# A change to a kernel

A Trainium2 kernel in Tile. Each change is traced through the code before it is run; then its result is given, and at the end why.

## The inputs

From the reference program:

~~~python
D_MODEL = 1024
BATCH = 1
SEQ = 256
DEPTH = 1
D_MIX = D_MODEL
MLSTM_HEADS = 4
MLSTM_DQK = D_MODEL // 16
MLSTM_DV = D_MODEL // 8
GDN_HEADS = 4
GDN_DK = D_MODEL // 8
GDN_DV = D_MODEL // 8
CONV_K = 4
CHUNK = 64
GATE_SOFTCAP = 15.0
ML_QK = MLSTM_HEADS * MLSTM_DQK
ML_V = MLSTM_HEADS * MLSTM_DV
GD_QK = GDN_HEADS * GDN_DK
GD_V = GDN_HEADS * GDN_DV
SPLIT_SIZES = (ML_QK, ML_QK, ML_V, ML_V, MLSTM_HEADS, MLSTM_HEADS,
               GD_QK, GD_QK, GD_V, GD_V, GDN_HEADS, GDN_HEADS)
SPLIT_OFFSETS = tuple(int(o) for o in np.cumsum(SPLIT_SIZES)[:-1])
D_IN_PROJ = int(sum(SPLIT_SIZES))
N_MEM = 256
XA_HEADS = 4
XA_DH = D_MODEL // XA_HEADS
N_EXPERTS = 32
TOP_K = 4
D_EXPERT = D_MODEL
SWIGLU_LIMIT = 7.0
SWIGLU_ALPHA = 1.702
MOE_BLOCK = 256
DEEPNORM_ALPHA = (2.0 * DEPTH) ** 0.25
DEEPNORM_BETA = (8.0 * DEPTH) ** -0.25
LN_EPS = 1e-5
NORM_EPS = 1e-6
kernel_name = 'hybrid_mlstm_gdn_memxattn_moe_deepnorm'
~~~

The reference program's inputs, by name, type and shape:

~~~text
x: float32 [1, 256, 1024]
mem: float32 [1, 256, 1024]
w_in: float32 [1, 1024, 3600]
mlstm_b_i: float32 [1, 4]
mlstm_b_f: float32 [1, 4]
mlstm_norm_w: float32 [1, 512]
gdn_conv_w: float32 [1, 4, 1536]
gdn_a_log: float32 [1, 4]
gdn_dt_bias: float32 [1, 4]
gdn_norm_w: float32 [1, 128]
w_out: float32 [1, 1024, 1024]
ln1_g: float32 [1, 1024]
ln1_b: float32 [1, 1024]
xa_wq: float32 [1, 1024, 1024]
xa_wk: float32 [1, 1024, 1024]
xa_wv: float32 [1, 1024, 1024]
xa_wo: float32 [1, 1024, 1024]
ln2_g: float32 [1, 1024]
ln2_b: float32 [1, 1024]
router_w: float32 [1, 1024, 32]
router_b: float32 [1, 32]
exp_w_gu: float32 [1, 32, 1024, 2048]
exp_b_gu: float32 [1, 32, 2048]
exp_w_down: float32 [1, 32, 1024, 1024]
exp_b_down: float32 [1, 32, 1024]
ln3_g: float32 [1, 1024]
ln3_b: float32 [1, 1024]
~~~

## The kernel

This version passes the check below. Parts that the changes do not touch are left out, as marked.

~~~python
import math
from contextlib import ExitStack
import concourse.bass as bass
import concourse.tile as tile
from concourse import mybir
from concourse.masks import make_identity
from concourse._compat import with_exitstack
F32 = mybir.dt.float32
F32R = mybir.dt.float32r
BF16 = mybir.dt.bfloat16
I32 = mybir.dt.int32
U32 = mybir.dt.uint32
AF = mybir.ActivationFunctionType
ALU = mybir.AluOpType
AX = mybir.AxisListType
P = 128
D = 1024
KT = 8
T = 256
NH = 4
NE = 32
SLOTS = 64
ALPHA = 2.0 ** 0.25
LN_EPS = 1e-5
NORM_EPS = 1e-6
BIG = 1.0e30
OFF = 10000.0
RSQRT_MAGIC = 1597463007.0
C_MLQ, C_MLK, C_MLV, C_MLO = 0, 256, 512, 1024
C_IF, C_GQ, C_GK, C_GV, C_GZ, C_BA = 1536, 1544, 2056, 2568, 3080, 3592
RINGS = (6, 5, 6)
@with_exitstack
def kernel_body(
# ... lines 34 to 36 left out
    gdn_norm_w, w_out, ln1_g, ln1_b, xa_wq, xa_wk, xa_wv, xa_wo, ln2_g, ln2_b,
    router_w, router_b, exp_w_gu, exp_b_gu, exp_w_down, exp_b_down, ln3_g, ln3_b,
    out,
    dbg=None,
    n_experts=NE,
    slots=SLOTS,
):
    nc = tc.nc
    dbg = dbg or {}
    cst = ctx.enter_context(tc.tile_pool(name="cst", bufs=1, side="left"))
    psp = ctx.enter_context(tc.tile_pool(name="psp", bufs=8, space=bass.MemoryType.PSUM))
    def psum(name):
        return psp.tile([P, 512], F32, tag="ps", name=name)
    def tap(name, ap, sl):
        if name in dbg:
            nc.sync.dma_start(dbg[name][sl], ap)
    ident = cst.tile([P, P], F32, tag="ident", name="ident")
    make_identity(nc, ident)
    rings = [ctx.enter_context(tc.tile_pool(name="ring0", bufs=RINGS[0], side="left"))]
    def chunk(name, r=0):
        return rings[r].tile([P, 2048], F32, tag=f"w{r}", name=name)
    com = ctx.enter_context(tc.tile_pool(name="com", bufs=1, side="left"))
    cw_s = ExitStack()
    cw = cw_s.enter_context(tc.tile_pool(name="cw", bufs=1, side="left"))
    mix_s = ExitStack()
    mix = mix_s.enter_context(tc.tile_pool(name="mix", bufs=1, side="right"))
    def ct(shape, tag, dtype=F32, name=None, bufs=None):
        return com.tile(shape, dtype, tag=tag, name=name or tag, bufs=bufs)
    def wt(shape, tag, dtype=F32, name=None, bufs=None):
        return cw.tile(shape, dtype, tag=tag, name=name or tag, bufs=bufs)
    def ft(shape, tag, dtype=F32, name=None, bufs=None):
        return mix.tile(shape, dtype, tag=tag, name=name or tag, bufs=bufs)
    x_sb = [ct([P, D], f"x{c}") for c in range(2)]
    for c in range(2):
        nc.sync.dma_start(x_sb[c], x[0, c * P:(c + 1) * P, :])
    gst = ft([P, KT, 16], "gst")
    nc.scalar.dma_start(gst[:, :, 0:8], w_in[0, :, C_IF:C_IF + 8].rearrange("(k p) c -> p k c", p=P))
    nc.scalar.dma_start(gst[:, :, 8:16], w_in[0, :, C_BA:C_BA + 8].rearrange("(k p) c -> p k c", p=P))
# ... lines 75 to 84 left out
    gnw = ft([P, P], "gnw")
    nc.scalar.dma_start(gnw, gdn_norm_w.to_broadcast([P, P]))
    mnw = ft([P, 512], "mnw")
    nc.scalar.dma_start(mnw, mlstm_norm_w.to_broadcast([P, 512]))
    def w_block(src, c0, name):
        tv = chunk(name).rearrange("p (k c) -> p k c", k=KT)
        nc.sync.dma_start(tv, src[0, :, c0:c0 + 256].rearrange("(k p) c -> p k c", p=P))
        return tv
    def split_block(tv):
        his, los = [], []
        for hf in range(2):
            hi = wt([P, 4, 256], "whi", F32R, bufs=3)
            lo = wt([P, 4, 256], "wlo", F32R, bufs=3)
            nc.scalar.activation(hi, tv[:, hf * 4:hf * 4 + 4, :], AF.Copy)
            nc.vector.tensor_sub(lo, tv[:, hf * 4:hf * 4 + 4, :], hi)
            his.append(hi)
            los.append(lo)
        return (lambda k, a, b: his[k // 4][:, k % 4, a:b]), (lambda k, a, b: los[k // 4][:, k % 4, a:b])
    def mm3(o, lh, ll, rh, rl, first, last):
        nc.tensor.matmul(o, lh, rh, start=first, stop=False)
        nc.tensor.matmul(o, lh, rl, start=False, stop=False)
        nc.tensor.matmul(o, ll, rh, start=False, stop=last)
    def proj_feat(o, wsp, j, xs):
        wh, wl = wsp
        for k in range(KT):
            mm3(o, wh(k, j * P, j * P + P), wl(k, j * P, j * P + P),
                xs[0][:, k, :], xs[1][:, k, :], k == 0, k == KT - 1)
    def proj_tok(o, wsp, c, xs):
        wh, wl = wsp
        for k in range(KT):
            mm3(o, xs[0][:, k, c * P:c * P + P], xs[1][:, k, c * P:c * P + P],
                wh(k, 0, 256), wl(k, 0, 256), k == 0, k == KT - 1)
    def transpose_split(src, c, xs):
        for q in range(2):
            ps = psum("ps_tr")
            pv = ps.rearrange("p (k t) -> p k t", k=4)
            for i in range(4):
                k = q * 4 + i
                nc.tensor.transpose(pv[:, i, :], src[:, k * P:k * P + P], ident)
            nc.scalar.activation(xs[0][:, q * 4:q * 4 + 4, c * P:c * P + P], pv, AF.Copy)
            nc.vector.tensor_sub(xs[1][:, q * 4:q * 4 + 4, c * P:c * P + P], pv,
                                 xs[0][:, q * 4:q * 4 + 4, c * P:c * P + P])
    def xs_pair(tag="xt"):
        return (ct([P, KT, T], tag + "h", F32R), ct([P, KT, T], tag + "l", F32R))
    def rsqrt(o, a, t):
        nc.vector.tensor_scalar(t.bitcast(I32), a.bitcast(I32), 1, None, ALU.logical_shift_right)
        nc.vector.tensor_scalar(o.bitcast(I32), t.bitcast(I32), -1.0, RSQRT_MAGIC, ALU.mult, ALU.add)
        for _ in range(3):
            nc.vector.tensor_tensor(t, o, o, ALU.mult)
            nc.vector.tensor_tensor(t, t, a, ALU.mult)
            nc.vector.tensor_scalar(t, t, -0.5, 1.5, ALU.mult, ALU.add)
            nc.vector.tensor_tensor(o, o, t, ALU.mult)
    def v4(a):
        return a.rearrange("p (h s) -> p h s", h=NH)
    def bc4(m):
        return m.unsqueeze(1).to_broadcast([P, NH, P])
    xs = xs_pair()
    for c in range(2):
        transpose_split(x_sb[c], c, xs)
    gpad = wt([P, KT, P], "whi", F32, "gpad", bufs=3)
    nc.gpsimd.memset(gpad, 0.0)
    for (dst, s) in ((0, 4), (32, 12), (64, 0), (96, 8)):
        nc.gpsimd.tensor_copy(gpad[:, :, dst:dst + 4], gst[:, :, s:s + 4])
    gph = wt([P, KT, P], "whi", F32R, "gph", bufs=3)
    gpl = wt([P, KT, P], "wlo", F32R, "gpl", bufs=3)
    nc.scalar.activation(gph, gpad, AF.Copy)
    nc.vector.tensor_sub(gpl, gpad, gph)
    ps_cv = psum("ps_cv")
    nc.tensor.transpose(ps_cv[:, 0:48], cvr, ident[0:48, 0:48])
    convw = ft([P, 4, 12], "convw")
    nc.vector.tensor_scalar(convw.rearrange("p j b -> p (j b)"), ps_cv[:, 0:48], 0.5, None, ALU.mult)
    ps_g = psum("ps_g")
    for k in range(KT):
        mm3(ps_g[:, 0:T], gph[:, k, :], gpl[:, k, :], xs[0][:, k, :], xs[1][:, k, :], k == 0, k == KT - 1)
    b15 = ft([P, 1], "b15")
    nc.vector.tensor_scalar(b15, bcol, 1.0 / 15.0, None, ALU.mult)
# ... lines 161 to 169 left out
    RA = ft([64, T], "RA")
    RD = ft([64, T], "RD")
    RB = ft([32, T], "RB")
    RC = ft([64, P], "RC")
# ... lines 174 to 187 left out
    nc.vector.tensor_tensor(r_t, r_t, r_e, ALU.subtract)
    nc.vector.scalar_tensor_tensor(r_t, r_f, 0.0, r_t, ALU.max, ALU.add)
    nc.vector.tensor_scalar(r_t, r_t, sgn, None, ALU.mult)
    cum = ft([64, T], "cum")
# ... lines 192 to 196 left out
    nc.vector.scalar_tensor_tensor(RA[0:32], r_i, 15.0, cum[0:32], ALU.mult, ALU.subtract)
    nc.vector.tensor_tensor_scan(RD[0:32, 0:P], ones_r[0:32], RA[0:32, 0:P], 0.0, ALU.mult, ALU.max)
    cmi = ft([32, 1], "cmi")
    nc.vector.tensor_tensor(cmi, RD[0:32, P - 1:P], cum[0:32, P - 1:P], ALU.add)
    nc.vector.tensor_tensor_scan(RD[0:32, P:T], ones_r[0:32], RA[0:32, P:T], cmi, ALU.mult, ALU.max)
    nc.vector.tensor_tensor(RB, RD[0:32], cum[0:32], ALU.add)
    nc.vector.tensor_scalar(RC[0:32], RA[0:32, 0:P], cum[0:32, P - 1:P], None, ALU.add)
    ps_c = psum("ps_c")
    for c in range(2):
        cs = slice(c * P, c * P + P)
        nc.tensor.transpose(ps_c[:, c * 160:c * 160 + 64], RA[:, cs], ident[0:64, 0:64])
        nc.tensor.transpose(ps_c[:, c * 160 + 64:c * 160 + 128], RD[:, cs], ident[0:64, 0:64])
        nc.tensor.transpose(ps_c[:, c * 160 + 128:c * 160 + 160], RB[:, cs], ident[0:32, 0:32])
    nc.tensor.transpose(ps_c[:, 320:384], RC, ident[0:64, 0:64])
    gc = ft([P, 384], "gcols")
    nc.vector.tensor_copy(gc, ps_c[:, 0:384])
# ... lines 213 to 223 left out
    nc.scalar.activation(eg1, gcum_c[1], AF.Exp)
    ti = ft([P, P], "r_f", I32, "ti")
    si = ft([P, P], "r_w", I32, "si")
    nc.gpsimd.iota(ti, pattern=[[0, P]], base=0, channel_multiplier=1)
    nc.gpsimd.iota(si, pattern=[[1, P]], base=0, channel_multiplier=0)
# ... lines 229 to 233 left out
    for lv in range(7):
        b = float(2 ** lv)
        m = ft([P, P], f"mask{lv}")
        nc.vector.tensor_scalar(m, xf, b, None, ALU.is_ge)
# ... lines 238 to 252 left out
    def conv_silu(ps, blk, o):
        y = ft([P, T], "cv_y", bufs=2)
        s = ft([P, T], "cv_s", bufs=2)
        nc.vector.tensor_scalar(y, ps, convw[:, 3, blk:blk + 1], None, ALU.mult)
        for sh in range(1, 4):
            nc.vector.scalar_tensor_tensor(y[:, sh:T], ps[:, 0:T - sh], convw[:, 3 - sh, blk:blk + 1], y[:, sh:T],
                                           ALU.mult, ALU.add)
        nc.scalar.activation(s, y, AF.Tanh)
        nc.vector.scalar_tensor_tensor(o, s, 1.0, y, ALU.add, ALU.mult)
    ps_q2 = None
    for (c0, blk0, kind) in ((C_GK, 4, "k"), (C_GV, 8, "v"), (C_GQ, 0, "q")):
        for hp in range(2):
            wsp = split_block(w_block(w_in, c0 + hp * 256, f"wg{kind}{hp}"))
            for j in range(2):
                h = hp * 2 + j
                ps = psum("ps_p")
                proj_feat(ps[:, 0:T], wsp, j, xs)
                if kind == "k":
                    conv_silu(ps[:, 0:T], blk0 + h, kT[h])
                    pt = psum("ps_t")
                    nc.tensor.transpose(pt[:, 0:P], kT[h][:, 0:P], ident)
                    nc.vector.tensor_scalar(k0[:, h, :], pt[:, 0:P], kend[:, h:h + 1], None, ALU.mult)
                elif kind == "q":
                    conv_silu(ps[:, 0:T], blk0 + h, qT[h])
                    sq = ft([P, T], "cv_s", name="sq", bufs=2)
                    nc.gpsimd.tensor_tensor(sq, qT[h], qT[h], ALU.mult)
                    if ps_q2 is None:
                        ps_q2 = psum("ps_q2")
                    nc.tensor.matmul(ps_q2[h * 32:h * 32 + 32, 0:T], ones_c, sq, start=True, stop=True)
                else:
# ... lines 283 to 285 left out
                    for c in range(2):
                        nc.tensor.transpose(pt[:, c * P:c * P + P], y[:, c * P:c * P + P], ident)
                    for c in range(2):
                        nc.scalar.activation(bv[c][:, h, :], pt[:, c * P:c * P + P], AF.Copy)
# ... lines 290 to 292 left out
    for c in range(2):
        nc.tensor.transpose(pt[:, c * P:c * P + P], q2[:, c * P:c * P + P], ident)
    rq = ft([P, 2, NH], "rq")
    rqa = ft([P, 2, NH], "rqa")
    rqt = ft([P, 2, NH], "rqt")
    nc.vector.tensor_scalar(rqa, pt[:, 0:T].rearrange("p (c h r) -> p c h r", c=2, h=NH)[:, :, :, 0],
                            NORM_EPS, float(P), ALU.add, ALU.mult)
    rsqrt(rq, rqa, rqt)
    rk = ft([P, 2, NH], "rk")
    rkt = ft([P, 2, NH], "rkt")
    QD, Nm = [], []
    qe = ft([P, NH, P], "qe")
    du_l, dl_l, pk_l = [], [], []
    for c in range(2):
        cs = slice(c * P, c * P + P)
        pg = psum("ps_gb")
        for h in range(NH):
            nc.tensor.matmul(pg[:, h * P:h * P + P], ident[0:64, 32 + h:33 + h].to_broadcast([64, P]), RD[:, cs],
                             start=True, stop=True)
        dl = ft([P, NH, P], f"n{c}", name="dl")
        du = ft([P, NH, P], f"qd{c}", name="du")
        for h in range(NH):
            gh = gcum_c[c][:, h:h + 1]
            nc.vector.scalar_tensor_tensor(du[:, h, :], pg[:, h * P:h * P + P], gh, up_neg, ALU.subtract, ALU.add)
            nc.vector.scalar_tensor_tensor(dl[:, h, :], pg[:, h * P:h * P + P], gh, low_neg, ALU.subtract, ALU.subtract)
        nc.scalar.activation(du, du, AF.Exp)
        nc.scalar.activation(dl, dl, AF.Exp, scale=-1.0)
# ... lines 320 to 323 left out
    for c in range(2):
# ... lines 325 to 330 left out
        for h in range(NH):
            nc.vector.scalar_tensor_tensor(jk, pk[:, h * P:h * P + P], 1.0, ident, ALU.mult, ALU.mult,
                                           accum_out=ssq[:, c, h:h + 1])
    nc.vector.tensor_scalar(ssq, ssq, NORM_EPS, None, ALU.add)
# ... lines 335 to 339 left out
    for c in range(2):
# ... lines 341 to 344 left out
        Nm.append(n)
    rsqrt(rk, ssq, rkt)
    for c in range(2):
        nc.vector.tensor_tensor(rk[:, c, :], rk[:, c, :], beta_c[c], ALU.mult)
    nbeg = ft([P, NH], "nbeg")
    nc.vector.scalar_tensor_tensor(nbeg, br2[:, 1, :], -1.0, eg1, ALU.mult, ALU.mult)
    for c in range(2):
        for h in range(NH):
            nc.gpsimd.tensor_scalar(bv[c][:, h, :], bv[c][:, h, :], rk[:, c, h:h + 1], None, ALU.mult)
    tms, ums = [], []
    for c in range(2):
# ... lines 356 to 359 left out
        nc.gpsimd.tensor_tensor(no, n, bc4(masks[0]), ALU.mult)
        nc.vector.tensor_tensor(tm, bc4(ident), no, ALU.subtract)
        pw = psum("ps_w")
        for h in range(NH):
            nc.tensor.transpose(pw[:, h * P:h * P + P], no[:, h, :], ident)
        nc.vector.tensor_tensor(um, bc4(ident), v4(pw), ALU.subtract)
        tms.append(tm)
        ums.append(um)
# ... lines 368 to 425 left out
    for h in range(NH):
        nc.tensor.matmul(po[:, h * P:h * P + P], qe[:, h, :], s1[:, h, :], start=True, stop=False)
        nc.tensor.matmul(po[:, h * P:h * P + P], QD[1][:, h, :], vn1[:, h, :], start=False, stop=True)
    o_ps.append(po)
    def head_out(c, po_h, dn, gate, col0, hs):
        k = len(hs)
        ss = ft([P, 4], "ho_s", bufs=2)
        f2 = ft([P, 4], "ho_f", bufs=2)
# ... lines 434 to 483 left out
    for hp in range(2):
# ... lines 485 to 487 left out
        for j in range(2):
            h = hp * 2 + j
            rows = slice(j * 64, j * 64 + 64)
            cm = pcm[:, j * T:j * T + T]
            nc.tensor.matmul(cm, ident[0:64, h:h + 1].to_broadcast([64, P]), RD, start=True, stop=True)
            pst = psum("ps_st")
            nc.tensor.matmul(pst[:, 0:T], mkT[rows, hp, 0:P], mqT[rows, hp, :], start=True, stop=True)
# ... lines 495 to 501 left out
            nc.tensor.matmul(pov[0][:, j, :], sd[:, 0, :], mv[0][:, h, :], start=True, stop=True)
            nc.tensor.matmul(pov[1][:, j, :], sd[:, 1, :], mv[0][:, h, :], start=True, stop=False)
            nc.tensor.matmul(pov[1][:, j, :], sd[:, 2, :], mv[1][:, h, :], start=False, stop=True)
        for c in range(2):
            dn = ft([P, 2], "dn", bufs=2)
            d1 = pov[c][:, :, P:P + 1].rearrange("p h o -> p (h o)")
            nc.vector.tensor_scalar(dn, d1, -1.0, None, ALU.mult)
            nc.vector.tensor_tensor(dn, dn, d1, ALU.max)
            nc.vector.tensor_tensor(dn, dn, em[c][:, hp * 2:hp * 2 + 2], ALU.max)
            nc.vector.reciprocal(dn, dn)
            head_out(c, lambda i: pov[c][:, i, 0:P], dn, og[c], 0, (hp * 2, hp * 2 + 1))
    for c in range(2):
        tap("mixed", mixed[c], slice(c * P, c * P + P))
    ms = xs_pair()
    for c in range(2):
        transpose_split(mixed[c], c, ms)
    mix_s.close()
    def bcast(src, tag):
        t = ct([P, D], tag)
        nc.scalar.dma_start(t, src.to_broadcast([P, D]))
        return t
    def layer_norm(pre, g, b, o, add_eng=None):
        st = ct([P, 2, 6], "ln_st", bufs=2)
        mv_ = ct([P, 2], "ln_mv", bufs=2)
        va = ct([P, 1], "ln_va", bufs=2)
        rs = ct([P, 1], "ln_rs", bufs=2)
        rt = ct([P, 1], "ln_rt", bufs=2)
        for q in range(2):
            nc.vector.bn_stats(st[:, q, :], pre[:, q * 512:q * 512 + 512])
        nc.vector.bn_aggr(mv_, st.rearrange("p a b -> p (a b)"))
        nc.vector.tensor_scalar(va, mv_[:, 1:2], LN_EPS, None, ALU.add)
        rsqrt(rs, va, rt)
        nc.vector.tensor_scalar(o, pre, mv_[:, 0:1], rs, ALU.subtract, ALU.mult)
        nc.vector.tensor_tensor(o, o, g, ALU.mult)
        (add_eng or nc.gpsimd).tensor_tensor(o, o, b, ALU.add)
    g_b = bcast(ln1_g, "lng")
    b_b = bcast(ln1_b, "lnb")
    for j in range(4):
        wsp = split_block(w_block(w_out, j * 256, f"wout{j}"))
        for c in range(2):
            ps = psum("ps_p")
            proj_tok(ps[:, 0:T], wsp, c, ms)
            js = slice(j * 256, j * 256 + 256)
            nc.vector.scalar_tensor_tensor(x_sb[c][:, js], x_sb[c][:, js], ALPHA, ps[:, 0:T], ALU.mult, ALU.add)
    for c in range(2):
        layer_norm(x_sb[c], g_b, b_b, x_sb[c], nc.vector)
        tap("x1", x_sb[c], slice(c * P, c * P + P))
    rings.append(ctx.enter_context(tc.tile_pool(name="ring1", bufs=RINGS[1], side="right", reuse_waits="tile")))
    att_s = ExitStack()
    att = att_s.enter_context(tc.tile_pool(name="att", bufs=1, side="right"))
    def at(shape, tag, dtype=F32, name=None, bufs=None):
        return att.tile(shape, dtype, tag=tag, name=name or tag, bufs=bufs)
    kTm = at([P, KT, T], "kTm")
    vm = [at([P, D], f"vm{c}") for c in range(2)]
    mem_sb = chunk("mem").rearrange("p (c f) -> p c f", c=2)
    nc.sync.dma_start(mem_sb, mem[0].rearrange("(c p) f -> p c f", p=P))
    mts = (at([P, KT, T], "mth", F32R), at([P, KT, T], "mtl", F32R))
    for c in range(2):
        transpose_split(mem_sb[:, c, :], c, mts)
    for j in range(4):
        wsp = split_block(w_block(xa_wk, j * 256, f"wk{j}"))
        for i in range(2):
            ps = psum("ps_p")
            proj_feat(ps[:, 0:T], wsp, i, mts)
            nc.scalar.activation(kTm[:, j * 2 + i, :], ps[:, 0:T], AF.Copy)
    for j in range(4):
        wsp = split_block(w_block(xa_wv, j * 256, f"wvm{j}"))
        for c in range(2):
            ps = psum("ps_p")
            proj_tok(ps[:, 0:T], wsp, c, mts)
            nc.scalar.activation(vm[c][:, j * 256:j * 256 + 256], ps[:, 0:T], AF.Copy)
    xs1 = xs_pair()
    for c in range(2):
        transpose_split(x_sb[c], c, xs1)
    qTm = at([P, KT, T], "mth", name="qTm")
    oth = (wt([P, KT, T], "mixed", F32R, "oth"), wt([P, KT, T], "otl", F32R))
    for h in range(NH):
        wsp = split_block(w_block(xa_wq, h * 256, f"wq{h}"))
        for i in range(2):
            ps = psum("ps_p")
            proj_feat(ps[:, 0:T], wsp, i, xs1)
            nc.scalar.activation(qTm[:, h * 2 + i, :], ps[:, 0:T], AF.Copy)
        ps_s = psum("ps_s")
        pr = at([P, 2, T], "pr", bufs=2)
        mx = at([P, 2], "sm_m", bufs=2)
        sm = at([P, 2], "sm_s", bufs=2)
        for c in range(2):
            for i in range(2):
                nc.tensor.matmul(ps_s[:, c * T:c * T + T], qTm[:, h * 2 + i, c * P:c * P + P], kTm[:, h * 2 + i, :],
                                 start=(i == 0), stop=(i == 1))
        nc.vector.tensor_reduce(mx, ps_s.rearrange("p (c m) -> p c m", c=2), AX.X, ALU.max)
        nc.vector.tensor_scalar(mx, mx, -1.0 / 16.0, None, ALU.mult)
        for c in range(2):
            nc.scalar.activation(pr[:, c, :], ps_s[:, c * T:c * T + T], AF.Exp, bias=mx[:, c:c + 1], scale=1.0 / 16.0,
                                 accum_out=sm[:, c:c + 1])
        nc.vector.reciprocal(sm, sm)
        for c in range(2):
            nc.vector.tensor_scalar(pr[:, c, :], pr[:, c, :], sm[:, c:c + 1], None, ALU.mult)
        pt = psum("ps_t")
        ptv = pt.rearrange("p (m t) -> p m t", m=2)
        for c in range(2):
            for m in range(2):
                nc.tensor.transpose(ptv[:, m, c * P:c * P + P], pr[:, c, m * P:m * P + P], ident)
        pT = at([P, 2, T], "pT", bufs=2)
        nc.scalar.activation(pT, ptv, AF.Copy)
        po = psum("ps_o")
        pov = po.rearrange("p (i t) -> p i t", i=2)
        for i in range(2):
            f = h * 2 + i
            for m in range(2):
                nc.tensor.matmul(pov[:, i, :], vm[m][:, f * P:f * P + P], pT[:, m, :], start=(m == 0), stop=(m == 1))
        nc.scalar.activation(oth[0][:, h * 2:h * 2 + 2, :], pov, AF.Copy)
        nc.vector.tensor_sub(oth[1][:, h * 2:h * 2 + 2, :], pov, oth[0][:, h * 2:h * 2 + 2, :])
    att_s.close()
    g_b = bcast(ln2_g, "lng")
    b_b = bcast(ln2_b, "lnb")
    for j in range(4):
        wsp = split_block(w_block(xa_wo, j * 256, f"wxo{j}"))
        for c in range(2):
            ps = psum("ps_p")
            proj_tok(ps[:, 0:T], wsp, c, oth)
            js = slice(j * 256, j * 256 + 256)
            nc.vector.scalar_tensor_tensor(x_sb[c][:, js], x_sb[c][:, js], ALPHA, ps[:, 0:T], ALU.mult, ALU.add)
    for c in range(2):
        layer_norm(x_sb[c], g_b, b_b, x_sb[c], nc.vector)
        tap("x2", x_sb[c], slice(c * P, c * P + P))
    cw_s.close()
    moe = ctx.enter_context(tc.tile_pool(name="moe", bufs=1, side="left"))
    rings.append(ctx.enter_context(tc.tile_pool(name="ring2", bufs=RINGS[2], side="right", reuse_waits="tile")))
    def mt(shape, tag, dtype=F32, name=None, bufs=None):
        return moe.tile(shape, dtype, tag=tag, name=name or tag, bufs=bufs)
    rw = mt([P, KT, NE], "rw")
    nc.scalar.dma_start(rw, router_w[0].rearrange("(k p) e -> p k e", p=P))
    rb = mt([P, NE], "rb")
    nc.scalar.dma_start(rb, router_b.to_broadcast([P, NE]))
    bgu = mt([P, 512], "bgu")
    nc.scalar.dma_start(bgu, exp_b_gu[0].rearrange("e (q f) -> (e q) f", f=512))
    bdn = mt([64, 512], "bdn")
    for h in range(2):
        nc.scalar.dma_start(bdn[h * 32:h * 32 + 32, :], exp_b_down[0, :, h * 512:h * 512 + 512])
    iom = mt([P, P], "iom")
    nc.gpsimd.iota(iom, pattern=[[0, 2], [1, SLOTS]], base=int(-OFF), channel_multiplier=0,
                   allow_small_or_imprecise_dtypes=True)
    ioe = mt([P, NE], "ioe")
    nc.gpsimd.iota(ioe, pattern=[[1, NE]], base=0, channel_multiplier=0, allow_small_or_imprecise_dtypes=True)
    before = mt([P, P], "before", BF16)
    ones_b = mt([P, P], "ones_b", BF16)
    nc.gpsimd.memset(before, 1.0)
    nc.gpsimd.memset(ones_b, 1.0)
    nc.gpsimd.affine_select(before, before, pattern=[[1, P]], compare_op=ALU.is_gt, fill=0.0, base=0, channel_multiplier=-1)
    idal = mt([P, P], "idal")
    nc.gpsimd.tensor_scalar(idal, ident, ALPHA, None, ALU.mult)
    xb = [[mt([P, D], f"xb{i}_{c}", BF16) for c in range(2)] for i in range(3)]
    G = mt([P, 2, 2, NE], "G")
    Gh = mt([P, 2, NE], "Gh")
    sel = mt([P, 2, NE], "sel", BF16)
    rank = mt([P, 2, NE], "rank")
    x2Tt = ct([P, 2, KT, P], "xth", name="x2Tt")
    x2T = [x2Tt[:, c] for c in range(2)]
    for c in range(2):
        for q in range(2):
            ps = psum("ps_tr")
            pv = ps.rearrange("p (k t) -> p k t", k=4)
            for i in range(4):
                k = q * 4 + i
                nc.tensor.transpose(pv[:, i, :], x_sb[c][:, k * P:k * P + P], ident)
            nc.scalar.activation(x2T[c][:, q * 4:q * 4 + 4, :], pv, AF.Copy)
        pl = psum("ps_l")
        for k in range(KT):
            nc.tensor.matmul(pl[:, 0:NE], x2T[c][:, k, :], rw[:, k, :], start=(k == 0), stop=(k == KT - 1))
        lg = mt([P, NE], "lg", bufs=2)
        nc.vector.tensor_tensor(lg, pl[:, 0:NE], rb, ALU.add)
        tap("lg", lg, slice(c * P, c * P + P))
        v8 = mt([P, 8], "v8", bufs=2)
        i8 = mt([P, 8], "i8", U32, bufs=2)
        f8 = mt([P, 8], "f8", bufs=2)
        nc.vector.max(v8, lg)
        nc.vector.max_index(i8, v8, lg)
        nc.vector.tensor_copy(f8, i8)
        eq = mt([P, NE, 4], "eq", bufs=2)
        nc.vector.tensor_tensor(eq, ioe.unsqueeze(2).to_broadcast([P, NE, 4]),
                                f8[:, 0:4].unsqueeze(1).to_broadcast([P, NE, 4]), ALU.is_equal)
        sf = mt([P, NE], "sf", bufs=2)
        nc.vector.tensor_reduce(sf, eq, AX.X, ALU.add)
        nc.vector.tensor_copy(sel[:, c, :], sf)
        pr_ = psum("ps_r")
        nc.tensor.matmul(pr_[:, 0:NE], before, sel[:, c, :], start=True, stop=(c == 0))
        if c == 1:
            nc.tensor.matmul(pr_[:, 0:NE], ones_b, sel[:, 0, :], start=False, stop=True)
        nc.vector.scalar_tensor_tensor(rank[:, c, :], sf, -OFF, pr_[:, 0:NE], ALU.mult, ALU.add)
        nm = mt([P, 1], "nm", bufs=2)
        g4 = mt([P, 4], "g4", bufs=2)
        gs = mt([P, 1], "gs", bufs=2)
        nc.vector.tensor_scalar(nm, v8[:, 0:1], -1.0, None, ALU.mult)
        nc.scalar.activation(g4, v8[:, 0:4], AF.Exp, bias=nm, accum_out=gs)
        nc.vector.reciprocal(gs, gs)
        nc.vector.tensor_scalar(g4, g4, gs, None, ALU.mult)
        nc.vector.tensor_tensor(eq, eq, g4.unsqueeze(1).to_broadcast([P, NE, 4]), ALU.mult)
        nc.vector.tensor_reduce(G[:, c, 0, :], eq, AX.X, ALU.add)
        nc.vector.tensor_copy(G[:, c, 1, :], G[:, c, 0, :])
        nc.vector.tensor_scalar(Gh[:, c, :], G[:, c, 0, :], 0.5, None, ALU.mult)
    r1t = ct([P, 2, D], "xtl", name="r1t")
    for c in range(2):
        r1 = r1t[:, c, :]
        nc.scalar.activation(xb[0][c], x_sb[c], AF.Copy)
        nc.vector.tensor_sub(r1, x_sb[c], xb[0][c])
        nc.scalar.activation(xb[1][c], r1, AF.Copy)
        nc.vector.tensor_sub(xb[2][c], r1, xb[1][c])
    acc = [[psum(f"acc{c}{h}") for h in range(2)] for c in range(2)]
    pgt = psum("ps_gt")
    for c in range(2):
        nc.tensor.transpose(pgt[0:64, c * P:c * P + P], G[:, c].rearrange("p a e -> p (a e)"), ident)
    GT = mt([64, T], "GT")
    nc.vector.tensor_copy(GT, pgt[0:64, 0:T])
    for c in range(2):
        for h in range(2):
            nc.tensor.matmul(acc[c][h], idal, x_sb[c][:, h * 512:h * 512 + 512], start=True, stop=False,
                             skip_group_check=True)
            nc.tensor.matmul(acc[c][h], GT[h * 32:h * 32 + 32, c * P:c * P + P], bdn[h * 32:h * 32 + 32, :],
                             start=False, stop=False, skip_group_check=True)
    xe_t = ct([P, 2, KT, SLOTS], "lng", name="xe_t")
    aT_t = ct([P, 2, 4, P], "lnb", name="aT_t")
    glu_t = ct([P, 4, 512], "xth", name="glu_t")
    lin_t = ct([P, 4, 512], "xtl", name="lin_t")
    slot_of = [r for r in range(3) for _ in range(RINGS[r])]
    n_chunk = [0]
    def w_chunk(src, name):
        t = chunk(name, slot_of[n_chunk[0] % len(slot_of)])
        n_chunk[0] += 1
        nc.sync.dma_start(t if len(src.shape) == 2 else t.rearrange("p (k f) -> p k f", k=2), src)
        return t
    def load_gu(e):
        return [w_chunk(exp_w_gu[0, e, k * P:k * P + P, :], f"gu{e}_{k}") for k in range(KT)]
    def load_dn(e):
        return [w_chunk(exp_w_down[0, e, i * 256:i * 256 + 256, :].rearrange("(k p) f -> p k f", p=P), f"dn{e}_{i}")
                for i in range(4)]
    def gather(e):
        oh = mt([P, 2, SLOTS], "oh", BF16, bufs=2)
        for c in range(2):
            nc.vector.tensor_scalar(oh[:, c, :], iom[:, 0:SLOTS], rank[:, c, e:e + 1], None, ALU.is_equal)
        ps = psum("ps_x")
        pv = ps.rearrange("p (k s) -> p k s", k=KT)
        for k in range(KT):
            for i in range(3):
                for c in range(2):
                    nc.tensor.matmul(pv[:, k, :], xb[i][c][:, k * P:k * P + P], oh[:, c, :],
                                     start=(i == 0 and c == 0), stop=(i == 2 and c == 1))
        xe = xe_t[:, e % 2]
        nc.scalar.activation(xe, pv, AF.Copy)
        return xe
    def scatter_weights(e):
        og_ = mt([P, 2, P], "ohg", bufs=2)
        for c in range(2):
            nc.vector.tensor_scalar(og_[:, c, :], iom, rank[:, c, e:e + 1], Gh[:, c, e:e + 1], ALU.is_equal, ALU.mult)
        ps = psum("ps_gp")
        for c in range(2):
            nc.tensor.transpose(ps[:, c * P:c * P + P], og_[:, c, :], ident)
        gp = mt([P, T], "gp", bufs=3)
        nc.vector.tensor_copy(gp, ps[:, 0:T])
        return gp
    def gate_up(e, xe, w):
        pgu = [psum("ps_glu"), psum("ps_lin")]
        for i in range(2):
            for h in range(2):
                q = i * 2 + h
                nc.tensor.matmul(pgu[i][h * 64:h * 64 + 64, :], ident[:, 4 * e + q:4 * e + q + 1].to_broadcast([P, 64]), bgu,
                                 start=True, stop=False, skip_group_check=True)
        for k in range(KT):
            for i in range(2):
                for h in range(2):
                    c0 = i * 1024 + h * 512
                    nc.tensor.matmul(pgu[i][h * 64:h * 64 + 64, :], xe[:, k, :], w[k][:, c0:c0 + 512],
                                     start=False, stop=(k == KT - 1), skip_group_check=True)
        gl = glu_t[:, e % 2, :]
        th = glu_t[:, 2 + e % 2, :]
        li = lin_t[:, e % 2, :]
        nc.vector.tensor_scalar(gl, pgu[0], 7.0, None, ALU.min)
        nc.scalar.activation(th, gl, AF.Tanh, scale=0.851)
        nc.vector.tensor_scalar(li, pgu[1], 7.0, -7.0, ALU.min, ALU.max)
        nc.vector.scalar_tensor_tensor(li, li, 1.0, gl, ALU.add, ALU.mult)
        nc.vector.scalar_tensor_tensor(li, th, 1.0, li, ALU.add, ALU.mult)
        ps = psum("ps_at")
        pv = ps.rearrange("p (c s) -> p c s", c=4)
        for c in range(4):
            nc.tensor.transpose(pv[:, c, :], li[:, c * P:c * P + P], ident)
        aT = aT_t[:, e % 2]
        nc.scalar.activation(aT, pv, AF.Copy)
        return aT
    def down(e, aT, w, gp, last):
        py = psum("ps_y")
        for kt in range(KT):
            h, c = kt // 4, kt % 4
            for o in range(2):
                nc.tensor.matmul(py[o * 64:o * 64 + 64, :], aT[:, c, h * 64:h * 64 + 64],
                                 w[kt // 2][:, (kt % 2) * 1024 + o * 512:(kt % 2) * 1024 + o * 512 + 512],
                                 start=(kt == 0), stop=(kt == KT - 1), skip_group_check=True)
        y = lin_t[:, 2 + e % 2, :]
        nc.vector.tensor_copy(y, py)
        for c in range(2):
            for h in range(2):
                nc.tensor.matmul(acc[c][h], gp[h * 64:h * 64 + 64, c * P:c * P + P], y[h * 64:h * 64 + 64, :],
                                 start=False, stop=last, skip_group_check=True)
    xe = gather(0)
    prev = None
    for e in range(n_experts):
        wg = load_gu(e)
        if prev is not None:
            wd = load_dn(e - 1)
        gp = scatter_weights(e)
        aT = gate_up(e, xe, wg)
        if e + 1 < n_experts:
            xe = gather(e + 1)
        if prev is not None:
            down(e - 1, prev[0], wd, prev[1], False)
        prev = (aT, gp)
    wd = load_dn(n_experts - 1)
    gb3 = rings[0].tile([P, 2, D], F32, tag="w0", name="gb3")
    nc.scalar.dma_start(gb3[:, 0, :], ln3_g.to_broadcast([P, D]))
    nc.scalar.dma_start(gb3[:, 1, :], ln3_b.to_broadcast([P, D]))
    down(n_experts - 1, prev[0], wd, prev[1], True)
    for c in range(2):
        st = mt([P, 2, 6], "l3s", bufs=2)
        mv_ = mt([P, 2], "l3m", bufs=2)
        va = mt([P, 1], "l3v", bufs=2)
        rs = mt([P, 1], "l3r", bufs=2)
        rt = mt([P, 1], "l3t", bufs=2)
        o = mt([P, D], "l3o", bufs=2)
        for h in range(2):
            nc.vector.bn_stats(st[:, h, :], acc[c][h])
        nc.vector.bn_aggr(mv_, st.rearrange("p a b -> p (a b)"))
        nc.vector.tensor_scalar(va, mv_[:, 1:2], LN_EPS, None, ALU.add)
        rsqrt(rs, va, rt)
        for h in range(2):
            hs = slice(h * 512, h * 512 + 512)
            nc.vector.tensor_scalar(o[:, hs], acc[c][h], mv_[:, 0:1], rs, ALU.subtract, ALU.mult)
            nc.vector.tensor_tensor(o[:, hs], o[:, hs], gb3[:, 0, hs], ALU.mult)
            nc.vector.tensor_tensor(o[:, hs], o[:, hs], gb3[:, 1, hs], ALU.add)
            nc.sync.dma_start(out[0, c * P:c * P + P, hs], o[:, hs])
_INS = ['x', 'mem', 'w_in', 'mlstm_b_i', 'mlstm_b_f', 'mlstm_norm_w', 'gdn_conv_w', 'gdn_a_log', 'gdn_dt_bias',
        'gdn_norm_w', 'w_out', 'ln1_g', 'ln1_b', 'xa_wq', 'xa_wk', 'xa_wv', 'xa_wo', 'ln2_g', 'ln2_b',
        'router_w', 'router_b', 'exp_w_gu', 'exp_b_gu', 'exp_w_down', 'exp_b_down', 'ln3_g', 'ln3_b']
_OUTS = [((1, 256, 1024), 'float32')]
def kernel(**inputs):
    import numpy as _np
    import concourse.bacc as _bacc
    import concourse.tile as _tile
    from concourse import mybir as _mybir
    from concourse.bass_utils import run_bass_kernel_spmd as _run
    nc = _bacc.Bacc("TRN2", target_bir_lowering=False, num_devices=1)
    arrays, args = {}, []
    for name in _INS:
        a = _np.ascontiguousarray(inputs[name])
        arrays[f"in_{name}_dram"] = a
        args.append(nc.dram_tensor(f"in_{name}_dram", a.shape, _mybir.dt.from_np(a.dtype), kind="ExternalInput").ap())
    for i, (shape, dtype) in enumerate(_OUTS):
        dt = _mybir.dt.from_np(_np.dtype(dtype))
        args.append(nc.dram_tensor(f"out_{i}_dram", shape, dt, kind="ExternalOutput").ap())
    with _tile.TileContext(nc) as tc:
        kernel_body(tc, *args)
    r = _run(nc, [arrays], core_ids=[0])
    got = tuple(r.results[0][f"out_{i}_dram"] for i in range(len(_OUTS)))
    return got[0]
~~~

## The check

Each version is built for the chip and then run in the instruction-level simulator with its race detector on. The run must end, and the outputs must be finite and agree with the reference within bounds. A version can fail by a data race, a semaphore race, a deadlock, NaN or inf, wrong values, a read of memory that it has not written, or a refusal by the build. The simulator fills memory that was never written with NaN and refuses most reads of bytes that still belong to an earlier tile. Tile gives a tile its slot at its first write; tiles of one tag take their slots in the order in which the code first writes them, while other ready work may be reordered; a deadlock over slots is found when the kernel is built.

## Change 1, to the kernel above

~~~diff
--- before.py
+++ after.py
@@ -700,6 +700,14 @@
         nc.vector.tensor_reduce(G[:, c, 0, :], eq, AX.X, ALU.add)
         nc.vector.tensor_copy(G[:, c, 1, :], G[:, c, 0, :])
         nc.vector.tensor_scalar(Gh[:, c, :], G[:, c, 0, :], 0.5, None, ALU.mult)
+    pcn = psum("ps_cn")
+    for c in range(2):
+        nc.tensor.matmul(pcn[0:1, 0:NE], ones_b[:, 0:1], sel[:, c, :], start=(c == 0), stop=(c == 1))
+    cnt = mt([1, 1], "cnt")
+    cnt_i = mt([1, 1], "cnt_i", I32)
+    nc.vector.tensor_reduce(cnt, pcn[0:1, 0:NE], AX.X, ALU.max)
+    nc.vector.tensor_copy(cnt_i, cnt)
+    cnt_v = nc.values_load(cnt_i, min_val=0, max_val=T)
     r1t = ct([P, 2, D], "xtl", name="r1t")
     for c in range(2):
         r1 = r1t[:, c, :]
@@ -735,10 +743,10 @@
     def load_dn(e):
         return [w_chunk(exp_w_down[0, e, i * 256:i * 256 + 256, :].rearrange("(k p) f -> p k f", p=P), f"dn{e}_{i}")
                 for i in range(4)]
-    def gather(e):
+    def gather(rk, b):
         oh = mt([P, 2, SLOTS], "oh", BF16, bufs=2)
         for c in range(2):
-            nc.vector.tensor_scalar(oh[:, c, :], iom[:, 0:SLOTS], rank[:, c, e:e + 1], None, ALU.is_equal)
+            nc.vector.tensor_scalar(oh[:, c, :], iom[:, 0:SLOTS], rk[c], None, ALU.is_equal)
         ps = psum("ps_x")
         pv = ps.rearrange("p (k s) -> p k s", k=KT)
         for k in range(KT):
@@ -746,25 +754,25 @@
                 for c in range(2):
                     nc.tensor.matmul(pv[:, k, :], xb[i][c][:, k * P:k * P + P], oh[:, c, :],
                                      start=(i == 0 and c == 0), stop=(i == 2 and c == 1))
-        xe = xe_t[:, e % 2]
+        xe = xe_t[:, b]
         nc.scalar.activation(xe, pv, AF.Copy)
         return xe
-    def scatter_weights(e):
+    def scatter_weights(rk, gh):
         og_ = mt([P, 2, P], "ohg", bufs=2)
         for c in range(2):
-            nc.vector.tensor_scalar(og_[:, c, :], iom, rank[:, c, e:e + 1], Gh[:, c, e:e + 1], ALU.is_equal, ALU.mult)
+            nc.vector.tensor_scalar(og_[:, c, :], iom, rk[c], gh[c], ALU.is_equal, ALU.mult)
         ps = psum("ps_gp")
         for c in range(2):
             nc.tensor.transpose(ps[:, c * P:c * P + P], og_[:, c, :], ident)
         gp = mt([P, T], "gp", bufs=3)
         nc.vector.tensor_copy(gp, ps[:, 0:T])
         return gp
-    def gate_up(e, xe, w):
+    def gate_up(bsel, xe, w, b):
         pgu = [psum("ps_glu"), psum("ps_lin")]
         for i in range(2):
             for h in range(2):
                 q = i * 2 + h
-                nc.tensor.matmul(pgu[i][h * 64:h * 64 + 64, :], ident[:, 4 * e + q:4 * e + q + 1].to_broadcast([P, 64]), bgu,
+                nc.tensor.matmul(pgu[i][h * 64:h * 64 + 64, :], bsel[:, q:q + 1].to_broadcast([P, 64]), bgu,
                                  start=True, stop=False, skip_group_check=True)
         for k in range(KT):
             for i in range(2):
@@ -772,9 +780,9 @@
                     c0 = i * 1024 + h * 512
                     nc.tensor.matmul(pgu[i][h * 64:h * 64 + 64, :], xe[:, k, :], w[k][:, c0:c0 + 512],
                                      start=False, stop=(k == KT - 1), skip_group_check=True)
-        gl = glu_t[:, e % 2, :]
-        th = glu_t[:, 2 + e % 2, :]
-        li = lin_t[:, e % 2, :]
+        gl = glu_t[:, b, :]
+        th = glu_t[:, 2 + b, :]
+        li = lin_t[:, b, :]
         nc.vector.tensor_scalar(gl, pgu[0], 7.0, None, ALU.min)
         nc.scalar.activation(th, gl, AF.Tanh, scale=0.851)
         nc.vector.tensor_scalar(li, pgu[1], 7.0, -7.0, ALU.min, ALU.max)
@@ -784,10 +792,10 @@
         pv = ps.rearrange("p (c s) -> p c s", c=4)
         for c in range(4):
             nc.tensor.transpose(pv[:, c, :], li[:, c * P:c * P + P], ident)
-        aT = aT_t[:, e % 2]
+        aT = aT_t[:, b]
         nc.scalar.activation(aT, pv, AF.Copy)
         return aT
-    def down(e, aT, w, gp, last):
+    def down(aT, w, gp, last, b):
         py = psum("ps_y")
         for kt in range(KT):
             h, c = kt // 4, kt % 4
@@ -795,30 +803,55 @@
                 nc.tensor.matmul(py[o * 64:o * 64 + 64, :], aT[:, c, h * 64:h * 64 + 64],
                                  w[kt // 2][:, (kt % 2) * 1024 + o * 512:(kt % 2) * 1024 + o * 512 + 512],
                                  start=(kt == 0), stop=(kt == KT - 1), skip_group_check=True)
-        y = lin_t[:, 2 + e % 2, :]
+        y = lin_t[:, 2 + b, :]
         nc.vector.tensor_copy(y, py)
         for c in range(2):
             for h in range(2):
                 nc.tensor.matmul(acc[c][h], gp[h * 64:h * 64 + 64, c * P:c * P + P], y[h * 64:h * 64 + 64, :],
                                  start=False, stop=last, skip_group_check=True)
-    xe = gather(0)
+    def cols(a, e):
+        return [a[:, c, e:e + 1] for c in range(2)]
+    xe = gather(cols(rank, 0), 0)
     prev = None
     for e in range(n_experts):
+        b = e % 2
         wg = load_gu(e)
         if prev is not None:
             wd = load_dn(e - 1)
-        gp = scatter_weights(e)
-        aT = gate_up(e, xe, wg)
+        gp = scatter_weights(cols(rank, e), cols(Gh, e))
+        aT = gate_up(ident[:, 4 * e:4 * e + 4], xe, wg, b)
         if e + 1 < n_experts:
-            xe = gather(e + 1)
+            xe = gather(cols(rank, e + 1), 1 - b)
         if prev is not None:
-            down(e - 1, prev[0], wd, prev[1], False)
+            down(prev[0], wd, prev[1], False, 1 - b)
         prev = (aT, gp)
     wd = load_dn(n_experts - 1)
     gb3 = rings[0].tile([P, 2, D], F32, tag="w0", name="gb3")
     nc.scalar.dma_start(gb3[:, 0, :], ln3_g.to_broadcast([P, D]))
     nc.scalar.dma_start(gb3[:, 1, :], ln3_b.to_broadcast([P, D]))
-    down(n_experts - 1, prev[0], wd, prev[1], True)
+    with tc.If(cnt_v > SLOTS):
+        with tc.For_i(0, n_experts) as e:
+            n_chunk[0] = 0
+            wg2 = [w_chunk(exp_w_gu[0, bass.ds(e, 1), k * P:k * P + P, :].rearrange("o p f -> (o p) f"), f"ov_gu{k}")
+                   for k in range(KT)]
+            wd2 = [w_chunk(exp_w_down[0, bass.ds(e, 1), i * 256:i * 256 + 256, :].rearrange("o (k p) f -> p (o k) f", p=P),
+                           f"ov_dn{i}") for i in range(4)]
+            rk0 = mt([P, 2], "ov_rk0")
+            gh0 = mt([P, 2], "ov_gh0")
+            bs0 = mt([P, 4], "ov_bs0")
+            for c in range(2):
+                nc.vector.tensor_copy(rk0[:, c:c + 1], rank[:, c, bass.ds(e, 1)])
+                nc.vector.tensor_copy(gh0[:, c:c + 1], Gh[:, c, bass.ds(e, 1)])
+            nc.vector.tensor_copy(bs0, ident[:, bass.ds(e * 4, 4)])
+            for rnd in range(1, T // SLOTS):
+                rk_ = mt([P, 2], "ov_rk")
+                nc.vector.tensor_scalar(rk_, rk0, -float(rnd * SLOTS), None, ALU.add)
+                rkc = [rk_[:, c:c + 1] for c in range(2)]
+                gp2 = scatter_weights(rkc, [gh0[:, c:c + 1] for c in range(2)])
+                b2 = 1 - (n_experts - 1) % 2
+                aT2 = gate_up(bs0, gather(rkc, b2), wg2, b2)
+                down(aT2, wd2, gp2, False, b2)
+    down(prev[0], wd, prev[1], True, (n_experts - 1) % 2)
     for c in range(2):
         st = mt([P, 2, 6], "l3s", bufs=2)
         mv_ = mt([P, 2], "l3m", bufs=2)
~~~

### Trace

1. The diff, hunk by hunk.
   - Hunk 1: PSUM tile `pcn` (tag "ps"), matmuls of `ones_b[:, 0:1]` with `sel`, new moe tags `cnt` and `cnt_i`, and `cnt_v = nc.values_load(...)`.
   - Hunks 2 to 6: `gather`, `scatter_weights`, `gate_up` and `down` take column lists and a half index `b` in place of `e`. They touch `xe_t`, `glu_t`, `lin_t`, `aT_t`.
   - Hunk 7, main loop: the same calls with `b = e % 2`, `1 - b` and `ident[:, 4 * e:4 * e + 4]`.
   - Hunk 7, overflow block: `tc.If(cnt_v > SLOTS)` around `tc.For_i(0, n_experts)`, with 12 `w_chunk` tiles per trip and new tags `ov_rk0`, `ov_gh0`, `ov_bs0`, `ov_rk`. The last `down` moves behind it.

2. Are the count's operands legal and written? `ones_b` is memset to 1.0 over [128,128] bf16. `sel[:, c, :]` is written by `nc.vector.tensor_copy(sel[:, c, :], sf)` for c = 0 and 1. The stationary operand is [128,1] and the moving one [128,32], so the output is [1,32] at partition 0: one row, 128 bytes, in one bank. Start is set at c = 0 and stop at c = 1. The sum is an integer up to 256, exact in fp32. VectorE reduces PSUM into SBUF, and the copy converts to int32. `cnt_i` is written before `values_load`. The bounds 0 and 256 hold, because a token selects an expert at most once.

3. Does `pcn` upset the eight PSUM banks? It is read by one reduce and then freed. `acc` takes four banks afterwards, leaving four to rotate. `gate_up` holds two banks, `ps_at` comes after them, and `ps_x`, `ps_gp` and `ps_y` are each evacuated to SBUF. The overflow block runs the same helpers one after another, so four rotating banks serve it.

4. Do the refactored helpers keep the old indices? At e = 0, b = 0: gather writes `xe_t[:, 0]`, `gate_up` uses `glu_t` halves 0 and 2 and `lin_t` 0, and the next gather writes `xe_t[:, 1]`. At e = 17, b = 1: the next gather uses 0, and `down` of expert 16 uses `lin_t` 2 + 0, as 16 % 2 gives. At e = 31, b = 1 and no next gather; the last `down` gets b = 1, so `lin_t` 3. `bsel[:, q:q + 1]` on `ident[:, 4e:4e+4]` selects column 4e + q; for e = 31 that ends at column 127. All match.

5. Does the overflow overwrite data that the delayed `down` still needs? `prev[0]` is `aT_t[:, 1]`. `b2 = 1 - 31 % 2 = 0`, so the block writes `aT_t[:, 0]`, `xe_t[:, 0]`, `glu_t` 0 and 2, and `lin_t` 0 and 2. The delayed `gp` holds one of three "gp" slots, leaving two for `gp2`. These halves are kept apart.

6. Is the arithmetic sound? `rank` holds position minus 10000 for selected tokens, and `iom` holds slot minus 10000. Subtracting 64, 128 or 192 maps positions 64 to 255 onto slots 0 to 63. Unselected tokens have rank 0 to 255, and minus 192 gives at least -192, far from -9937. The accumulator writes carry `start=False`, and the final `down` still carries the stop flag. Values are as intended if the block can run.

7. Does the moe pool still fit? The printed tiles, taken at 32-byte granularity per partition:
   - `ident` 512.
   - Rings 17 × 8192 = 139264.
   - Printed com tags: `x0` and `x1` 8192, `xth` and `xtl` 16384, `lng` and `lnb` 8192, LN statistics 384; together 33152.
   - Moe: 37504, including `xb` 12288, `l3o` 8192, `gp` 3072, `bgu` 2048, `bdn` 2048 and `ohg` 2048.
   
   The sum is 210432. Six new tags of 32 bytes add 192, giving 210624. The Trainium skill's SBUF page gives about 208 KiB usable, so about 2,200 bytes remain. Left-out com tags, if any, cannot be counted; the growth is small.

8. Which ring slots are occupied on entry to the `If`? The main loop and the last `load_dn` create 32 × 12 = 384 chunks. The last four are numbers 380 to 383. `slot_of` has 17 entries: 0 to 5 are ring 0, 6 to 10 ring 1, 11 to 16 ring 2. 17 × 22 = 374, so the four land on entries 6, 7, 8 and 9, all ring 1. They are `wd` for expert 31. Next `gb3 = rings[0].tile(... tag="w0" ...)` takes one ring 0 slot, and its two DMAs are written before the `If`.

9. When are those freed? `wd` is read by `down(prev[0], wd, prev[1], True, ...)`, which now stands after the `If`. `gb3` is read in the final loop by `gb3[:, 0, hs]` and `gb3[:, 1, hs]`, also after it. Those readers work on `acc` after the overflow rounds have added to it, so they cannot move ahead of the block; the `If` is scheduled as a unit. One "w0" slot and four "w1" slots therefore stay taken throughout.

10. What does one loop trip request? `n_chunk[0] = 0`, so entries 0 to 11 are used. `wg2[0..5]` take six "w0" tiles, `wg2[6..7]` and `wd2[0..2]` take five "w1" tiles, and `wd2[3]` takes one "w2" tile.

11. Could these tiles share slots one after another? `gate_up` in round 1 reads `w[k]` for k = 0 to 7, and rounds 2 and 3 read the same tiles again. All eight `wg2` tiles must be live from round 1 until round 3's `gate_up`. Ring 0 has `RINGS[0] = 6` slots: six weights plus `gb3` make seven. `ov_gu5`, the sixth weight, waits for a slot held either by `gb3`, released only after the block, or by `ov_gu0` to `ov_gu4`, released only after round 3, which itself needs `ov_gu5` for k = 5.

12. Does allocation order open a way out? Tiles of one tag are first written in code order, and `gb3` precedes `ov_gu0`. Were `gb3` later, the ring would suffice; it is not. Ring 1 shows the same: five slots, four held by `wd`, and `ov_gu6` and `ov_gu7` are both needed by round 1. The second has no slot, and the `down` that would free `wd` stands behind the block.

13. Does a false condition at run time avoid this? Slots are assigned while the kernel is built, and the body is scheduled whether or not `cnt_v` exceeds 64. The cycle exists for any input.

14. Remaining places. The dynamic reads `rank[:, c, bass.ds(e, 1)]`, `Gh[...]` and `ident[:, bass.ds(e * 4, 4)]` stay within 32, 32 and 128 columns and are SBUF operands of VectorE. The DRAM patterns rearrange to [128, 2048] and [128, 2, 1024], matching the tiles. No illegal operand shows.

15. Weighing. Two independent slot cycles, on "w0" (seven live tiles in six slots) and on "w1" (four held plus two needed at once in five), are certain on every schedule and are met when slots are assigned. The tight space total and the untested dynamic slices are only possible refusals. The forecast is a deadlock found by the build.

Verdict before the run: it deadlocks (chance of passing: 3 in 100).

### Result

The version deadlocked.

~~~text
DeadlockException: Deadlock detected!
Tile ov_gu0_8727 (needed by I-8714, BassTileConditionalBlock from kernel.py::832) is waiting for a slot of tag 'w0' of pool 'ring0' (bufs=6); only 1 of that tag's slots is held (by gb3_8711), but this control-flow block can't start until as many are free as its body uses.
If the tiles on a line above must be live at the same time, raise bufs= for their tag or give some of them another tag.
  line 892, in kernel: with _tile.TileContext(nc) as tc:
~~~

## Trying a fix

Step 11 found the "w0" fault: the message's `ov_gu0_8727` needs all of `bufs=6`, and `gb3_8711` holds 1 until after the block. Step 12 found the same slip on "w1", held by the last `wd`. Both loads belong behind the block, ahead of their readers.

~~~diff
--- before.py
+++ after.py
@@ -826,8 +826,4 @@
             down(prev[0], wd, prev[1], False, 1 - b)
         prev = (aT, gp)
-    wd = load_dn(n_experts - 1)
-    gb3 = rings[0].tile([P, 2, D], F32, tag="w0", name="gb3")
-    nc.scalar.dma_start(gb3[:, 0, :], ln3_g.to_broadcast([P, D]))
-    nc.scalar.dma_start(gb3[:, 1, :], ln3_b.to_broadcast([P, D]))
     with tc.If(cnt_v > SLOTS):
         with tc.For_i(0, n_experts) as e:
@@ -852,4 +848,8 @@
                 aT2 = gate_up(bs0, gather(rkc, b2), wg2, b2)
                 down(aT2, wd2, gp2, False, b2)
+    wd = load_dn(n_experts - 1)
+    gb3 = rings[0].tile([P, 2, D], F32, tag="w0", name="gb3")
+    nc.scalar.dma_start(gb3[:, 0, :], ln3_g.to_broadcast([P, D]))
+    nc.scalar.dma_start(gb3[:, 1, :], ln3_b.to_broadcast([P, D]))
     down(prev[0], wd, prev[1], True, (n_experts - 1) % 2)
     for c in range(2):
~~~

No ring tile is now live across the block, so its six "w0", five "w1" and one "w2" tiles fit. The later `load_dn` starts at entry 12 and takes four of six ring 2 slots; space does not grow. The risk is a hidden fault: `acc` still holds four of eight "ps" slots and `prev[1]` one of three "gp" slots, and the block may demand more than remain. The dynamic slices are also untried. Chance of passing: 58 in 100.

The patched version deadlocked.

~~~text
DeadlockException: Deadlock detected!
Tile gp_8756 (needed by I-8703, BassTileConditionalBlock from kernel.py::828) is waiting for a slot of tag 'gp' (without tag= or offset=, a tile's tag is its name) of pool 'moe' (bufs=3); only 1 of that tag's slots is held (by gp_8630), but this control-flow block can't start until as many are free as its body uses.
If the tiles on a line above must be live at the same time, raise bufs= for their tag or give some of them another tag.
  line 892, in kernel: with _tile.TileContext(nc) as tc:
~~~

### A second try, on top of the first

The ring fault no longer shows; the first patch moved past it, and a fault it hid now appears. `gp_8756` is a "gp" tile of the block, and `gp_8630` likely is expert 31's, kept in `prev[1]` until the `down` after the block. Each trip calls `scatter_weights` for `rnd` 1, 2 and 3, so the body may use all `bufs=3`, while one is held and two are free. Step 5 granted two to `gp2`. The change set this off by calling the helper inside the block with the delayed tile alive. The rounds need slots that nothing outside holds. Tag "l3o" has two slots of 4096 bytes, first used after the block; `gp2` needs 1024. A fourth "gp" slot would also do, but costs space.

~~~diff
--- before.py
+++ after.py
@@ -758,5 +758,5 @@
         nc.scalar.activation(xe, pv, AF.Copy)
         return xe
-    def scatter_weights(rk, gh):
+    def scatter_weights(rk, gh, tag="gp", bufs=3):
         og_ = mt([P, 2, P], "ohg", bufs=2)
         for c in range(2):
@@ -765,5 +765,5 @@
         for c in range(2):
             nc.tensor.transpose(ps[:, c * P:c * P + P], og_[:, c, :], ident)
-        gp = mt([P, T], "gp", bufs=3)
+        gp = mt([P, T], tag, name="gp", bufs=bufs)
         nc.vector.tensor_copy(gp, ps[:, 0:T])
         return gp
@@ -844,5 +844,5 @@
                 nc.vector.tensor_scalar(rk_, rk0, -float(rnd * SLOTS), None, ALU.add)
                 rkc = [rk_[:, c:c + 1] for c in range(2)]
-                gp2 = scatter_weights(rkc, [gh0[:, c:c + 1] for c in range(2)])
+                gp2 = scatter_weights(rkc, [gh0[:, c:c + 1] for c in range(2)], "l3o", 2)
                 b2 = 1 - (n_experts - 1) % 2
                 aT2 = gate_up(bs0, gather(rkc, b2), wg2, b2)
~~~

The block then requests no "gp" slot, and both "l3o" slots are free before it; the final `o` tiles come later in that tag's order. Two slots suffice, since each round's `gp2` dies at its `down`. The tag keeps its size, so space does not grow. The remaining risk is "ps": `acc` holds four of eight slots and the body has 18 such tiles, though the message did not name that tag. The loop's dynamic slices are still unproven. Chance of passing: 66 in 100.

The patched version passed the check.

The passing run confirms the two load moves and the "l3o" tag together; neither move ran without the other, and nothing was run on a chip. In try 1, "needs all of `bufs=6`" fits the block's body: `ov_gu0` takes one slot. The patch cures the slot faults for the check. It gives up issuing the last `wd` and `gb3` loads ahead of the block, and `gp2` of round 3 waits for round 1's `down`. A fourth "gp" slot was not run.

## Why change 1 failed

The rule is the one that the messages print: where a tag's held slots belong to tiles that a control-flow block does not use, the block can't start until as many of that tag's slots are free as its body uses, and a tile whose readers must stay behind the block cannot free one first. Before the change no block stood between the last `load_dn`, `gb3` or the delayed "gp" tile and their readers, so each held slot was released by work that could go on. The same rule covers all three tags.

On a chip. The build stops while the instructions are being ordered, so no program exists and nothing reaches a chip.

The trace in hindsight. Steps 8 to 12 decided it. Step 11 lets the body start and stall at `ov_gu5`; by the message the block is stopped at entry, over the same shortage. Step 12's remark that the ring would suffice with `gb3` later holds: the run of try 1 got past the rings.

Step 1 is false in "Hunk 7": the diff has six hunks, and the main loop and overflow block are in the sixth, with `down`. Its "Hunks 2 to 6" for the helpers is right.

The ring 1 cycle was not run alone; try 1 removed it together with the other. Step 5's "leaving two for `gp2`" counts rightly but does not suffice: the run of try 1 shows that the body uses more than the two free. Step 3's four rotating banks serve the patched version. Step 14's dynamic slices are accepted by the build in the patched version, which keeps them. The printed run does not show whether `cnt_v > SLOTS` held, so it does not show that the block's body was executed.

Step 9 reaches the right end by a reason that is false for `wd`: the matmuls in `down` that read `wd` write `py`, not `acc`. They stay behind the block because `py` is a "ps" tile, and the block's "ps" tiles come before it in the order of first writes.

To carry over. When a control-flow block is put between a tile's first write and its last read, count per tag the slots held across the block by tiles that its body does not use plus those its body uses, and compare with `bufs`, for helper tiles such as `gp` as well as for the rings. Resetting a ring counter such as `n_chunk` does not free the slots that earlier tiles still hold.
